# A change to a kernel

A Trainium2 kernel in Tile. Each change is traced through the code before it is run; then its result is given, and at the end why.

## The inputs

From the reference program:

~~~python
D_MODEL = 1024
BATCH = 1
SEQ = 256
DEPTH = 2
GLA_HEADS = 4
GLA_KEY = D_MODEL // 2
GLA_VAL = D_MODEL
GLA_DK = GLA_KEY // GLA_HEADS
GLA_DV = GLA_VAL // GLA_HEADS
GLA_GATE_RANK = 16
GLA_TAU = 16.0
GLA_CHUNK = 64
GLA_SPLITS = (GLA_KEY, GLA_KEY, GLA_VAL, GLA_VAL, GLA_GATE_RANK)
GLA_COLS = 2 * GLA_KEY + 2 * GLA_VAL + GLA_GATE_RANK
RWKV_DIM = D_MODEL // 2
RWKV_HEAD = 64
RWKV_HEADS = RWKV_DIM // RWKV_HEAD
RWKV_DECAY_RANK = 64
RWKV_A_RANK = 64
RWKV_G_RANK = 128
RWKV_SPLITS = (RWKV_DIM, RWKV_DECAY_RANK, RWKV_DIM, RWKV_DIM, RWKV_A_RANK, RWKV_G_RANK)
RWKV_COLS = 3 * RWKV_DIM + RWKV_DECAY_RANK + RWKV_A_RANK + RWKV_G_RANK
RWKV_LN_EPS = 64e-5
N_IN = GLA_COLS + RWKV_COLS + 2 * D_MODEL
FFN_DIM = ((8 * D_MODEL // 3 + 255) // 256) * 256
N_EXPERTS = 8
MOE_TOP_K = 2
MOE_FFN = 7 * D_MODEL // 2
N_DENSE = (DEPTH + 1) // 2
N_MOE = DEPTH // 2
NORM_EPS = 1e-6
kernel_name = 'hybrid_gla_rwkv7_moe_adaln'
~~~

The reference program's inputs, by name, type and shape:

~~~text
x: float32 [1, 256, 1024]
c: float32 [1, 1024]
w_ada: float32 [2, 1024, 6144]
b_ada: float32 [2, 6144]
ln1_g: float32 [2, 1024]
ln2_g: float32 [2, 1024]
w_in: float32 [2, 1024, 6928]
gla_alpha_up: float32 [2, 16, 512]
gla_alpha_b: float32 [2, 512]
gla_norm_g: float32 [2, 1024]
gla_w_o: float32 [2, 1024, 1024]
rwkv_mu: float32 [2, 1792]
rwkv_w0: float32 [2, 512]
rwkv_w2: float32 [2, 64, 512]
rwkv_a0: float32 [2, 512]
rwkv_a2: float32 [2, 64, 512]
rwkv_g2: float32 [2, 128, 512]
rwkv_k_k: float32 [2, 512]
rwkv_k_a: float32 [2, 512]
rwkv_r_k: float32 [2, 8, 64]
rwkv_lnx_g: float32 [2, 512]
rwkv_lnx_b: float32 [2, 512]
rwkv_w_o: float32 [2, 512, 1024]
w_out: float32 [2, 1024, 1024]
ffn_w1: float32 [1, 1024, 2816]
ffn_w3: float32 [1, 1024, 2816]
ffn_w2: float32 [1, 2816, 1024]
moe_router: float32 [1, 1024, 8]
moe_w1: float32 [1, 8, 1024, 3584]
moe_w3: float32 [1, 8, 1024, 3584]
moe_w2: float32 [1, 8, 3584, 1024]
lnf_g: float32 [1024]
~~~

## The kernel

This version passes the check below. Parts that the changes do not touch are left out, as marked.

~~~python
import math
from contextlib import ExitStack, nullcontext
import numpy as np
import concourse.bass as bass
import concourse.tile as tile
from concourse import mybir
F32 = mybir.dt.float32
F32R = mybir.dt.float32r
I32 = mybir.dt.int32
BF16 = mybir.dt.bfloat16
AF = mybir.ActivationFunctionType
ALU = mybir.AluOpType
AX = mybir.AxisListType
PSUM = bass.MemoryType.PSUM
P = 128
T = 256
D = 1024
KC = 8
L = 2
FFN = 2816
NF = FFN // P
MF = 3584
NJ = MF // 512
NE = 8
C_DECAY = 0.5 * math.exp(-0.5)
VEC = [("b_ada", 48), ("ln1", 8), ("ln2", 8), ("alpha_b", 4), ("norm_g", 8), ("mu", 14), ("w0", 4), ("a0", 4),
       ("k_k", 4), ("k_a", 4), ("r_k", 4), ("lnx_g", 4), ("lnx_b", 4)]
VOFF = {}
# ... lines 29 to 32 left out
NVEC = _o
XW = P + NE
CST = [("ident", 128), ("one", 1), ("blk", 128), ("amask", 128), ("iota", 128), ("rev", 8), ("trilx", 128)]
COFF = {}
# ... lines 37 to 40 left out
NCST = _o
NCST1 = COFF["trilx"][0]
GATE_SEQ = [("q", 0), ("k", 0), ("a", 0), ("a", 1), ("q", 1), ("k", 1), ("a", 2), ("a", 3), ("g", 0), ("g", 1),
            ("q", 2), ("k", 2), ("a", 4), ("a", 5), ("g", 2), ("g", 3), ("q", 3), ("k", 3), ("a", 6), ("a", 7),
            ("g", 4), ("g", 5), ("g", 6), ("g", 7)]
_A = [14 + n for n, (kind, _) in enumerate(GATE_SEQ) if kind == "a"]
PRE = [0, 1] + _A[:4]
NPRE = len(PRE)
def constants():
    c = np.zeros((P, NCST), np.float32)
    def put(n, a):
        c[:a.shape[0], COFF[n][0]:COFF[n][0] + a.shape[1]] = a
    i = np.arange(P)
    put("ident", np.eye(P))
    put("one", np.ones((P, 1)))
    put("blk", (i[:, None] // 64 == i[None, :] // 64).astype(np.float32))
    s, t = i[:, None] % 64, i[None, :] % 64
# ... lines 58 to 64 left out
def mtiles(w):
    k, m = w.shape[-2:]
    w = w.reshape(w.shape[:-2] + (k // P, P, m // P, P))
    n = w.ndim
    return np.transpose(w, tuple(range(n - 4)) + (n - 3, n - 2, n - 4, n - 1))
def cols(a):
    return np.swapaxes(a.reshape(a.shape[:-1] + (-1, P)), -1, -2)
def pack(inp):
# ... lines 73 to 93 left out
    t = np.stack([tl[n][:, :, i] for n, i in seq], 1)
    t = t.reshape(L, len(seq) // 2, 2, P, KC * P).transpose(0, 1, 3, 2, 4)
    o["win"] = np.ascontiguousarray(t).reshape(L, len(seq) // 2, P, 2048)
    w0 = np.stack([tl[n][0, :, i] for n, i in [seq[j] for j in PRE]], 2)
    o["win0"] = np.ascontiguousarray(w0.transpose(1, 0, 2, 3)).reshape(KC, P, NPRE * P)
# ... lines 99 to 104 left out
    o["alpha"] = f["gla_alpha_up"]
    def units(w, n):
        t = mtiles(w)
        l, _, m, k, _ = t.shape
        return np.ascontiguousarray(t.reshape(l, P, m // n, n, k * P).transpose(0, 2, 1, 3, 4)).reshape(
            l, m // n, P, n * k * P)
    o["wog"] = units(f["gla_w_o"], 2)
    o["wor"] = units(f["rwkv_w_o"], 4)
    o["wout"] = units(f["w_out"], 2)
    a, b = mtiles(f["ffn_w1"])[0], mtiles(f["ffn_w3"])[0]
    o["f13"] = np.ascontiguousarray(np.stack([a, b], 2).transpose(1, 0, 2, 3, 4)).reshape(NF, P, 2048)
# ... lines 116 to 124 left out
class K:
    def __init__(self, tc, A, ctx):
        self.tc, self.nc, self.A, self.ctx = tc, tc.nc, A, ctx
        self.cp = ctx.enter_context(tc.tile_pool(name="cp", bufs=1))
        self.ps = ctx.enter_context(tc.tile_pool(name="ps", bufs=1, space=PSUM))
        self.side = None
        self.late = []
        self.phase = 0
    def pj(self):
        return self.ps.tile([P, 512], F32, name="pj", bufs=3)
    def pc(self):
        return self.ps.tile([P, 512], F32, name="pc", bufs=2)
    def pg(self):
        return self.ps.tile([P, 512], F32, name="pg", bufs=2)
    def load_consts(self):
        nc, A, cp, st = self.nc, self.A, self.cp, self.st
        self.x = cp.tile([P, KC, T], F32, name="x")
        self.c = cp.tile([P, KC], F32, name="c")
        nc.sync.dma_start(self.c, A["cT"])
        nc.scalar.dma_start(self.x, A["xT"])
        self.vec = cp.tile([P, L, NVEC], F32, name="vec")
        nc.sync.dma_start(self.vec, A["vec"].rearrange("l p n -> p l n"))
        self.cst = cp.tile([P, NCST1], F32, name="cst")
        nc.scalar.dma_start(self.cst, A["cst"][:, :NCST1])
        self.bf = cp.tile([P, 2, P], BF16, name="bf")
        nc.gpsimd.memset(self.bf[:, 1], 1.0)
        self.router = cp.tile([P, KC * NE], F32, name="router")
        self.gmask = st.tile([P, P], I32, name="gmask")
        self.smask = st.tile([P, T], F32, name="smask")
        self.lnf = cp.tile([P, KC], F32, name="lnf")
        self.mod = [cp.tile([P, 48], F32, name=f"mod{l}") for l in range(L)]
        self.sbd = [st.tile([P, 4, P], F32, name=f"sbd{i}") for i in range(2)]
        for s in self.sbd:
            nc.gpsimd.memset(s, 0.0)
        self.att = st.tile([P, 2, P], F32, name="att0"), st.tile([P, 2, P], F32, name="att1")
        for a in self.att:
            nc.gpsimd.memset(a, 0.0)
        self.c32 = st.tile([P, KC, 32], F32, name="c32")
        sg = cp.tile([P, KC], F32, name="csg")
        nc.scalar.activation(sg, self.c, AF.Silu)
        nc.vector.tensor_copy(self.c32, sg[:, :, None].to_broadcast([P, KC, 32]))
    def load_late(self):
        nc, A = self.nc, self.A
        nc.scalar.dma_start(self.gmask, A["gmask"])
        nc.scalar.dma_start(self.smask, A["smask"])
        nc.scalar.dma_start(self.lnf, A["lnf"])
        nc.scalar.dma_start(self.router, A["router"])
        tri = self.cp.tile([P, P], F32, name="dg")
        nc.scalar.dma_start(tri, A["cst"][:, NCST1:])
        nc.vector.tensor_copy(self.bf[:, 0], tri)
    def k(self, n):
        a, b = COFF[n]
        return self.cst[:, a:b]
    def v(self, l, n, i=None):
        a, b = VOFF[n]
        if i is None:
            return self.vec[:, l, a:b]
        return self.vec[:, l, a + i:a + i + 1]
    def ahead(self):
        if self.todo:
            l, g, kc = self.todo.pop(0)
            w = self.st.tile([P, D], F32, name="araw", bufs=ARAW_BUFS)
            self.nc.sync.dma_start(w, self.A["wada"][l, kc * P:(kc + 1) * P, g * D:(g + 1) * D])
            self.units.append((l, g, kc, w))
    def pace(self, n):
        self.paced += n
        if self.paced >= PACE[self.phase]:
            self.paced -= PACE[self.phase]
            self.feed()
    def feed(self):
        nc = self.nc
        if self.late:
            self.late.pop(0)()
        if not self.units:
            self.ahead()
        if not self.units:
            return
        l, g, kc, w = self.units.pop(0)
        if kc == 0:
            self.acc = self.st.tile([P, D], F32, name="aacc", bufs=AACC_BUFS)
        acc = self.acc
        nc.gpsimd.tensor_tensor(w if kc else acc, w, self.c32[:, kc, 0:1].to_broadcast([P, D]), ALU.mult)
        if kc:
            nc.gpsimd.tensor_tensor(acc, acc, w, ALU.add)
        if kc == KC - 1:
            self.late = self.finish(l, g, acc)
        self.ahead()
    def finish(self, l, g, acc):
        nc = self.nc
        rows = []
        def sums():
            ps = self.ps.tile([P, 512], F32, name="ada")
            for j in range(4):
                nc.tensor.matmul(ps[32 * j:32 * j + 32, :T], self.k("one").to_broadcast([P, 32]),
                                 acc[:, j * T:(j + 1) * T], start=True, stop=True)
            rows.append(self.st.tile([P, T], F32, name="arows"))
            nc.scalar.activation(rows[0], ps[:, :T], AF.Copy)
        def turn():
            pt = self.ps.tile([P, 512], F32, name="ada")
            for b in range(2):
                nc.tensor.transpose(pt[:, b * P:(b + 1) * P], rows[0][:, b * P:(b + 1) * P], self.k("ident"))
            o = self.mod[l][:, g * 8:g * 8 + 8].rearrange("p (j b) -> p j b", j=4)
            a, _ = VOFF["b_ada"]
            nc.vector.tensor_tensor(
                o, pt[:, :T].rearrange("p (b j q) -> p j b q", b=2, j=4)[:, :, :, 0],
                self.vec[:, l, a + g * 8:a + g * 8 + 8].rearrange("p (j b) -> p j b", j=4), ALU.add)
            self.have = l * 6 + g
        return [sums, turn]
    def need(self, l, g):
        while self.have < l * 6 + g:
            if self.late:
                self.late.pop(0)()
            else:
                self.feed()
    def gain(self, l, which):
        self.need(l, 1 if which == 1 else 4)
        nc = self.nc
        A = self.cp.tile([P, KC], F32, name=f"gain{which}{l}")
        o = 8 if which == 1 else 32
        nc.vector.scalar_tensor_tensor(A, self.mod[l][:, o:o + 8], 1.0, self.v(l, f"ln{which}"), ALU.add, ALU.mult)
        sh = self.mod[l][:, 0:8] if which == 1 else self.mod[l][:, 24:32]
        return A, sh
    def stat_start(self):
        self.ss = self.pc()
    def stat(self, kc, pair=False, later=False):
        nc = self.nc
        sq = self.st.tile([P, T], F32, name="sq", bufs=2)
        nc.scalar.activation(sq, self.x[:, kc, :], AF.Square)
        if pair:
            if kc % 2 == 0:
                self.sq = sq
                return
            nc.vector.tensor_tensor(sq, sq, self.sq, ALU.add)
        def sums():
            for tt in range(2):
                nc.tensor.matmul(self.ss[:, tt:tt + 1], sq[:, tt * P:(tt + 1) * P], self.k("one"),
                                 start=kc < 2 - (not pair) and tt == 0, stop=kc == KC - 1, skip_group_check=True)
        if later:
            return sums
        sums()
    def rsq(self, src, n, scale=None, eps=None, floor=None):
        nc = self.nc
        w = self.cp.tile([P, 3, 16], F32, name="rsq", bufs=2)
        m, y, t = [w[:, i, :n] for i in range(3)]
        if floor is None:
            nc.vector.tensor_scalar(m, src, scale, eps, ALU.mult, ALU.add)
        else:
            nc.vector.tensor_scalar(m, src, floor, None, ALU.max)
        nc.vector.tensor_scalar(y.bitcast(I32), m.bitcast(I32), -0.5, float(0x5f200000), ALU.mult, ALU.add)
        for a, b in RSQ:
            nc.vector.tensor_tensor(t, y, y, ALU.mult)
            nc.vector.scalar_tensor_tensor(t, t, b, m, ALU.mult, ALU.mult)
            nc.vector.scalar_tensor_tensor(y, t, a, y, ALU.add, ALU.mult)
        return y
    def spread(self, out, cols):
        for tt in range(2):
            self.nc.tensor.matmul(out[:, tt * P:(tt + 1) * P], cols[tt], self.k("ident"), start=True, stop=True)
    def rstd(self):
        y = self.rsq(self.ss[:, :2], 2, 1.0 / D, 1e-6)
        rs = self.pc()[:, :T]
        self.spread(rs, [y[:, i:i + 1].to_broadcast([P, P]) for i in range(2)])
        return rs
    def split(self, src):
        nc = self.nc
        w = src.shape[-1]
        hi = self.st.tile([P, 512], F32R, name="hi", bufs=SPLIT_BUFS)
        lo = self.st.tile([P, 512], F32R, name="lo", bufs=SPLIT_BUFS)
        nc.scalar.activation(hi[:, :w], src, AF.Copy)
        nc.vector.tensor_tensor(lo[:, :w], src, hi[:, :w].bitcast(F32), ALU.subtract)
        return hi, lo
    def raw(self, ap, side=False):
        if side and self.side:
            w = self.side.tile([P, 2048], F32, name="raw2", bufs=4)
        else:
            w = self.st.tile([P, 2048], F32, name="raw", bufs=RAW_BUFS)
        if len(ap.shape) == 2:
            w = w[:, :ap.shape[1]]
        self.nc.sync.dma_start(w if len(ap.shape) == 2 else w.rearrange("p (a n) -> p a n", a=ap.shape[1]), ap)
        return w
    def project(self, w, act):
        nc = self.nc
        nk = w.shape[-1] // P
        self.pace(nk)
        o = self.pj()[:, :T]
        ah, al = act
        for g in range(0, nk, 4):
            hi, lo = self.split(w[:, g * P:(g + 4) * P])
            for i in range(4):
                kc = g + i
                s = slice(i * P, i * P + P)
                nc.tensor.matmul(o, hi[:, s], ah[:, kc, :], start=kc == 0, stop=False)
                nc.tensor.matmul(o, hi[:, s], al[:, kc, :], start=False, stop=False)
                nc.tensor.matmul(o, lo[:, s], ah[:, kc, :], start=False, stop=kc == nk - 1)
        return o
    def norm_split(self, kcs, gain, sh, rs, hh, hl, tmp):
        nc = self.nc
        for kc in kcs:
            t = tmp()
            nc.vector.scalar_tensor_tensor(t, self.x[:, kc, :], gain[:, kc:kc + 1], rs, ALU.mult, ALU.mult)
            nc.scalar.activation(hh[:, kc, :], t, AF.Identity, bias=sh[:, kc:kc + 1])
            nc.vector.scalar_tensor_tensor(hl[:, kc, :], t, sh[:, kc:kc + 1], hh[:, kc, :].bitcast(F32),
                                           ALU.add, ALU.subtract)
RSQ = ((1.68185903, -0.70388303), (1.5 + 4.755e-7, -0.5 - 1.585e-7))
RAW_BUFS = 3
HEAD = 2
WOUT = ((2, 'BT'), (3, 'TT'))
MOE_BUFS = 15
PLACES = [f"raw{i}" for i in range(6)] + ["acts", "late"] + [f"raw{i}" for i in range(6, MOE_BUFS)]
FIRST = ["acts", "late"] + [f"raw{i}" for i in (6, 7, 8, 4, 5, 12, 13, 14, 9, 10, 11, 2, 3, 1, 0)] + ["y"]
PACE = (18, 18, 18)
ARAW_BUFS = 2
AACC_BUFS = 2
SPLIT_BUFS = 5
R_BUFS = 6
G_BUFS = 9
SPLIT_MOE = 3
SUB = 1024
LOOK = 2
PRESPLIT = 3
DELAY = (2, 2, 4, 6, 6)
LAST = (1, 1, 2, 3, 3)
BACK = 6
SCATTER = (1, 2, 4, 5, 6, 7, 8, 9, 10, 11)
LOADS = {mybir.EngineType.SP}
ORDERED = {mybir.EngineType.PE, mybir.EngineType.DVE, mybir.EngineType.Activation}
def start(k, dp, hh, hl, tmp):
    nc, A = k.nc, k.A
    ps = k.rstd()
    rs = dp.tile([P, 512], F32, name="mis")[:, :T]
    nc.scalar.activation(rs, ps, AF.Copy)
    gain = k.cp.tile([P, KC], F32, name="gain10")
    ident, mod, b, ln = k.k("ident"), k.mod[0], k.v(0, "b_ada"), k.v(0, "ln1")
    slots = iter(("O", "UV", "BT", "TT", "AR", "BK", "vt"))
    acc = [k.pj() for _ in range(3)] + [k.pg() for _ in range(2)]
    wa, wi = {}, {}
    def load(a, i):
        if a == 0:
            w = dp.tile([P, 4096], F32, name="big")
            wa[a] = w[:, :2048], w[:, 2048:]
            for h in range(2):
                nc.sync.dma_start(wa[a][h], A["wad0"][a, h])
        elif a < 4:
            wa[a] = [k.raw(A["wad0"][a, h]) for h in range(2)]
        if i >= 0:
            for kc in (2 * i, 2 * i + 1):
                if kc < KC - 1:
                    wi[kc] = dp.tile([P, 2048], F32, name=next(slots))[:, :NPRE * P]
                    nc.sync.dma_start(wi[kc], A["win0"][kc])
                else:
                    wi[kc] = k.raw(A["win0"][kc])
    def scale(a):
        ps = k.ps.tile([P, 512], F32, name="ada")
        for h in range(2):
            for i in range(4):
                for j in range(4):
                    nc.tensor.matmul(ps[32 * j:32 * j + 32, :P], k.c32[:, 4 * h + i, :],
                                     wa[a][h][:, (4 * i + j) * P:(4 * i + j + 1) * P], start=h + i == 0,
                                     stop=h * i == 3)
        rows = k.st.tile([P, T], F32, name="arows")[:, :P]
        nc.scalar.activation(rows, ps[:, :P], AF.Copy)
        pt = k.ps.tile([P, 512], F32, name="ada")
        nc.tensor.transpose(pt[:, :P], rows, ident)
        for g in (1, 0):
            s = slice(8 * g + 2 * a, 8 * g + 2 * a + 2)
            nc.vector.tensor_tensor(mod[:, s], pt[:, 64 * g:64 * g + 64:32], b[:, s], ALU.add)
        s = slice(2 * a, 2 * a + 2)
        nc.vector.scalar_tensor_tensor(gain[:, s], mod[:, 8 + 2 * a:10 + 2 * a], 1.0, ln[:, s], ALU.add, ALU.mult)
        k.norm_split((2 * a, 2 * a + 1), gain, mod[:, 0:8], rs, hh, hl, tmp)
    def products(kc):
        for g in range(0, NPRE, 4):
            hi, lo = k.split(wi[kc][:, g * P:min(g + 4, NPRE) * P])
            for m in range(g, min(g + 4, NPRE)):
                o = acc[m // 2][:, m % 2 * T:m % 2 * T + T]
                q = slice((m - g) * P, (m - g + 1) * P)
                nc.tensor.matmul(o, hi[:, q], hh[:, kc, :], start=kc == 0 and m % 2 == 0, stop=False,
                                 skip_group_check=True)
                nc.tensor.matmul(o, hi[:, q], hl[:, kc, :], start=False, stop=False, skip_group_check=True)
                nc.tensor.matmul(o, lo[:, q], hh[:, kc, :], start=False, stop=kc == KC - 1, skip_group_check=True)
    load(0, -1)
    scale(0)
    for a in range(4):
# ... lines 406 to 409 left out
        products(2 * a + 1)
    return {i: acc[m // 2][:, m % 2 * T:m % 2 * T + T] for m, i in enumerate(PRE)}
def mixer(k, l):
    tc, nc, A = k.tc, k.nc, k.A
    ctx, loads = ExitStack(), ExitStack()
    dp = ctx.enter_context(tc.tile_pool(name=f"mix{l}", bufs=1, reuse_waits="tile"))
    loads.enter_context(tc.manual_schedule(engines=LOADS))
    def t1(w=T):
        return dp.tile([P, w], F32, name="t1" if w == T else f"t{w}", bufs=R_BUFS if w == T else 1)
    made = []
    def g1():
        return made.pop() if made else dp.tile([P, T], F32, name="g1", bufs=G_BUFS)
    V = lambda n, i: k.v(l, n, i)
    ident, blk = k.k("ident"), k.k("blk")
    sm = dp.tile([P, 1024], F32, name="sm")
    al = dp.tile([16, 512], F32, name="al")
    wpa = dp.tile([P, P], F32, name="wpa")
    dv = dp.tile([P, 26], F32, name="dv")
    hh = dp.tile([P, KC, T], F32R, name="hh")
    hl = dp.tile([P, KC, T], F32R, name="hl")
    pre = {} if l else start(k, dp, hh, hl, t1)
    W = {}
    def unit(u):
        if u not in W:
            W[u] = k.raw(A["win"][l, u])
        return W[u]
# ... lines 436 to 447 left out
    sgd = dp.tile([P, T], F32, name="sgd")
    pas = dp.tile([16, T], F32, name="pas")
    PC = dp.tile([P, 4, 4], F32, name="PC")
    O = dp.tile([P, 8, T], F32, name="O")
    big = dp.tile([P, 4096], F32, name="big")
    ff = dp.tile([P, 4, T], F32, name="ff")
    UV = dp.tile([P, 4, 8, 64], F32, name="UV")
    bv = dp.tile([P, 4, T], F32, name="bv")
    mis = dp.tile([P, 512], F32, name="mis")
    BT = dp.tile([P, 4, 512], F32, name="BT")
    TT = dp.tile([P, 32, 64], F32, name="TT")
    TW = dp.tile([P, 32, 32], F32, name="TW")
    zt = dp.tile([P, 240], F32, name="zt")
    AR = dp.tile([P, 4, 4, 2, 64], F32, name="AR")
# ... lines 462 to 465 left out
    ta = dp.tile([P, 8, T], F32, name="ta")
    gss = dp.tile([P, 8], F32, name="gss")
    made.append(g1())
    BK = dp.tile([P, 4, 4, 2, 64], F32, name="BK")
    vt = dp.tile([P, 2, 1024], F32, name="vt")
    act = (hh, hl)
    for i in [i for i in pre if i > 13]:
        nc.scalar.activation(ta[:, GATE_SEQ[i - 14][1]], pre.pop(i), AF.Tanh, scale=0.5)
    def tile_of(i):
        w = unit(i // 2)
        return w[:, (i % 2) * 1024:(i % 2) * 1024 + 1024]
    def proj(i):
        return pre.pop(i) if i in pre else k.project(tile_of(i), act)
    def shift(ps, i):
        o = t1()
        nc.scalar.activation(o, ps, AF.Identity, scale=omu[:, i:i + 1])
        nc.vector.scalar_tensor_tensor(o[:, 1:], ps[:, :T - 1], V("mu", i), o[:, 1:], ALU.mult, ALU.add)
        return o
    wdad = shift(proj(0), 12)
# ... lines 485 to 490 left out
    for kc in range(KC):
# ... lines 492 to 494 left out
        nc.tensor.matmul(pap[:16, :T], lo[:, s], hh[:, kc, :], start=False, stop=kc == KC - 1)
    nc.scalar.activation(pas, pap[:16, :T], AF.Copy)
    PP, IP, AI, KK = [big[:, i * 1024:(i + 1) * 1024].rearrange("p (h t) -> p h t", h=4) for i in range(4)]
    for hp in range(2):
# ... lines 499 to 521 left out
    ch = lambda a: a.rearrange("p (c t) -> p c t", c=4)
    def head_sums(ps, ht, sq):
        for tt in range(2):
            nc.tensor.matmul(ps[:, tt * 8 + 2 * ht:tt * 8 + 2 * ht + 2], sq[:, tt * P:(tt + 1) * P], blk[:, ::64],
                             start=ht == 0 and tt == 0, stop=ht == 3, skip_group_check=True)
    def head_cols(y, to):
        nc.scalar.activation(to.rearrange("p (i n) -> p i n", n=64), y[:, :, None].to_broadcast([P, 16, 64]), AF.Copy)
        return lambda ht: [to[:, (tt * 8 + 2 * ht) * 64:(tt * 8 + 2 * ht + 2) * 64] for tt in range(2)]
    pss = k.pc()
    def turned(vs, ht):
        pv = k.pc()
        for c in range(4):
            nc.tensor.transpose(pv[0:64, c * P:(c + 1) * P], vs[:, c * 64:(c + 1) * 64], ident)
        nc.scalar.activation(UV[0:64, :, 2 * ht:2 * ht + 2, :].rearrange("p c h v -> p c (h v)"),
                             pv[0:64].rearrange("p (c n) -> p c n", c=4), AF.Copy)
    vs = None
    for ht in range(4):
# ... lines 539 to 571 left out
    AT = dp.tile([P, 32, P], F32, name="big")
    am = k.k("amask")[:, None, :].to_broadcast([P, 4, P])
    for ht in range(4):
        for par in range(2):
# ... lines 576 to 580 left out
            nc.vector.tensor_tensor(AT[:, 2 * ht + par:32:8, :], pa_.rearrange("p (c n) -> p c n", c=4), am, ALU.mult)
        pt = k.pc()
        for c in range(4):
            nc.tensor.transpose(pt[:, c * P:(c + 1) * P], BK[:, ht, c].rearrange("p a t -> p (a t)"), ident)
        nc.scalar.activation(BT[:, :, ht * P:(ht + 1) * P], pt.rearrange("p (c n) -> p c n", c=4), AF.Copy)
    Z = dp.tile([P, 32, 32], F32, name="ff")
    nc.gpsimd.memset(TT[96:128, :, 0:32], 0.0)
    for q in range(2):
        s = slice(64 + 32 * q, 96 + 32 * q)
        nc.vector.transpose(Z[s], AT[s, :, 32 * q:32 * q + 32].rearrange("p m t -> p t m"))
    for s in range(1, 31):
        n = 31 - s
        zz = zt[64:128, :n * s].rearrange("p (t j) -> p t j", j=s)
        nc.vector.tensor_tensor(zz, Z[64:128, s + 1:, s:s + 1].to_broadcast([64, n, s]),
                                Z[64:128, s:s + 1, 0:s].to_broadcast([64, n, s]), ALU.mult)
        nc.vector.tensor_tensor(Z[64:128, s + 1:, 0:s], Z[64:128, s + 1:, 0:s], zz, ALU.add)
    nc.vector.memset(Z[64:128].rearrange("p t s -> p (t s)")[:, ::33], 1.0)
# ... lines 598 to 600 left out
    for half in range(2):
# ... lines 602 to 606 left out
        nc.scalar.activation(TW[96:128, half * 16:half * 16 + 16, :],
                             pw[96:128].rearrange("p (m s) -> p m s", m=16), AF.Copy)
    for half in range(2):
        pw = k.pc()
# ... lines 611 to 614 left out
        nc.scalar.activation(TT[64:96, half * 16:half * 16 + 16, 32:64],
                             pw[64:96].rearrange("p (m s) -> p m s", m=16), AF.Copy)
    Y = dp.tile([P, 4, T], F32, name="TW")
    PCb = lambda p, c: PC[64 * p:64 * p + 64, :, c:c + 1].to_broadcast([64, 4, 64])
    for c in range(4):
        S, Sn = k.sbd[c % 2], k.sbd[(c + 1) % 2]
# ... lines 621 to 625 left out
        for h in range(8):
            nc.tensor.matmul(px[64:128, h * 64:h * 64 + 64], AT[0:64, c * 8 + h, 0:64], UV[0:64, c, h, :],
                             start=c == 0 and h == 0, stop=True, skip_group_check=True)
        xs = mis
        nc.scalar.activation(xs[64:128], px[64:128], AF.Copy)
        pu = k.pc()
        for h in range(8):
# ... lines 633 to 635 left out
        if c < 3:
# ... lines 637 to 642 left out
            for p in range(2):
# ... lines 644 to 646 left out
                if c:
                    nc.vector.tensor_tensor(o, blkp, S[s, :, 64 * p:64 * p + 64], ALU.add)
                    nc.vector.tensor_tensor(o, o, PCb(p, c), ALU.mult)
                else:
                    nc.vector.tensor_tensor(o, blkp, PCb(p, c), ALU.mult)
        py = k.pc()
# ... lines 653 to 656 left out
        for h in range(8):
            ht, p = h // 2, h % 2
            nc.tensor.matmul(py[64 * p:64 * p + 64, ht * 64:ht * 64 + 64], UV[:, c, h, :], AT[:, c * 8 + h, 64:128],
                             start=c == 0 and ht == 0, stop=True, skip_group_check=True)
        nc.scalar.activation(Y[:, :, c * 64:c * 64 + 64], py[:, :T].rearrange("p (h t) -> p h t", h=4), AF.Copy)
    yhl = dp.tile([P, 8, T], F32R, name="AR")
    yh, yl = yhl[:, 0:4], yhl[:, 4:8]
# ... lines 664 to 673 left out
    for ht in range(4):
# ... lines 675 to 680 left out
        nc.vector.tensor_tensor(u, u, pg[:, :T], ALU.mult)
        nc.scalar.activation(yh[:, ht], u, AF.Copy)
        nc.vector.tensor_tensor(yl[:, ht], u, yh[:, ht].bitcast(F32), ALU.subtract)
    def values(half):
# ... lines 685 to 696 left out
        for tt in range(2):
            nc.scalar.activation(vt[:, tt, half * 512:half * 512 + 512], pv[tt], AF.Copy)
    def decays():
        e, zb = O[:, 0:4], O[:, 4:8]
# ... lines 701 to 715 left out
    def decay(h):
        eb, enb = g1(), g1()
        nc.scalar.activation(eb, lb[:, h], AF.Exp, scale=1.0 / 16)
        nc.scalar.activation(enb, lb[:, h], AF.Exp, scale=-1.0 / 16)
        return eb, enb
    def head(qp, eb):
        qe = g1()
        nc.vector.scalar_tensor_tensor(qe, qp, float(128 ** -0.5), eb, ALU.mult, ALU.mult)
        return qe
    def head2(h, kp, qe, eb, enb):
        ke = g1()
        nc.vector.tensor_tensor(ke, kp, enb, ALU.mult)
        kd = g1()
        nc.vector.tensor_tensor(ch(kd), ch(ke), ch(eb)[:, :, 63:64].to_broadcast([P, 4, 64]), ALU.mult)
        yield
        att = k.att[h % 2]
        pa_ = k.pg()
        for p in range(2):
            q = slice(p * P, p * P + P)
            nc.tensor.matmul(pa_[:, q], ke[:, q], qe[:, q], start=True, stop=True)
        nc.vector.copy_predicated(att, k.gmask[:, None, :].to_broadcast([P, 2, P]),
                                  pa_[:, :T].rearrange("p (a n) -> p a n", a=2))
        pt = k.pg()
        for p in range(2):
            q = slice(p * P, p * P + P)
            nc.tensor.transpose(pt[:, q], kd[:, q], ident)
        kdt = g1()
        nc.scalar.activation(kdt, pt[:, :T], AF.Copy)
        yield
        pk = [k.pg(), k.pg()]
# ... lines 746 to 749 left out
        Ss = [g1()]
        nc.scalar.activation(Ss[0], pk[0][:, :T], AF.Copy)
        for c, o in ((1, pk[1][:, :T]), (2, pk[0][:, T:])):
            S = g1()
# ... lines 754 to 757 left out
        for d in range(2):
            vs = slice(h * T + d * P, h * T + d * P + P)
            for p in range(2):
                nc.tensor.matmul(po[:, d * T + p * P:d * T + p * P + P], vt[:, p, vs], att[:, p, :],
                                 start=d == 0 and p == 0, stop=False, skip_group_check=True)
            for c in range(1, 4):
                nc.tensor.matmul(po[:, d * T + c * 64:d * T + c * 64 + 64], Ss[c - 1][:, d * P:(d + 1) * P],
                                 qe[:, c * 64:c * 64 + 64], start=False, stop=True, skip_group_check=True)
        po3 = po.rearrange("p (d t) -> p d t", d=2)
        nc.scalar.activation(O[:, 2 * h:2 * h + 2], po3, AF.Copy)
        pq = k.pg()
        sq = g1(), g1()
# ... lines 770 to 773 left out
        for tt in range(2):
            nc.tensor.matmul(pq[:, tt:tt + 1], sq[0][:, tt * P:(tt + 1) * P], k.k("one"), start=tt == 0, stop=True,
                             skip_group_check=True)
        nc.vector.tensor_copy(gss[:, 2 * h:2 * h + 2], pq[:, :2])
    def gate(i, pg):
        u = g1()
        nc.scalar.activation(u, pg, AF.Tanh, scale=0.5)
        nc.vector.scalar_tensor_tensor(u, u, 1.0, pg, ALU.add, ALU.mult)
        nc.vector.tensor_tensor(O[:, i], u, O[:, i], ALU.mult)
# ... lines 783 to 786 left out
    for n, (kind, i) in enumerate(GATE_SEQ):
        if (kind, i) == ("q", 2):
            values(1)
        if kind == "a" and not l and 14 + n in PRE:
            continue
        ps = proj(14 + n)
        for g in list(heads.values()):
            next(g, None)
        if kind == "q":
            qes[i] = head(ps, ebs[i][0])
        elif kind == "k":
            heads[i] = head2(i, ps, qes[i], *ebs[i])
            next(heads[i])
            if i < 3:
                ebs[i + 1] = decay(i + 1)
        elif kind == "a":
            nc.scalar.activation(ta[:, i], ps, AF.Tanh, scale=0.5)
        else:
            for _ in heads.pop(i // 2, ()):
                pass
            gate(i, ps)
    oh = dp.tile([P, 8, T], F32R, name="BK")
    ol = dp.tile([P, 8, T], F32R, name="vt")
    gsr = k.rsq(gss, 8, 1.0 / 256, 1e-5)
    for h in range(4):
        pb = k.pg()
        k.spread(pb, [gsr[:, 2 * h + tt:2 * h + tt + 1].to_broadcast([P, P]) for tt in range(2)])
        for d in range(2):
            i = 2 * h + d
            u = g1()
            nc.vector.scalar_tensor_tensor(u, O[:, i], V("norm_g", i), pb[:, :T], ALU.mult, ALU.mult)
            nc.scalar.activation(oh[:, i], u, AF.Copy, scale=0.5)
            nc.vector.scalar_tensor_tensor(ol[:, i], u, 0.5, oh[:, i].bitcast(F32), ALU.mult, ALU.subtract)
    for i in range(8):
        if i % 2 == 0:
            w = k.raw(A["wog"][l, i // 2])
        py = k.project(w[:, (i % 2) * 1024:(i % 2) * 1024 + 1024], (oh, ol))
        nc.vector.scalar_tensor_tensor(ta[:, i], ta[:, i], 1.0, py, ALU.add, ALU.mult)
    mh = dp.tile([P, 8, T], F32R, name="BK")
    ml = dp.tile([P, 8, T], F32R, name="vt")
    late = {}
    for u, n in WOUT:
        late[u] = dp.tile([P, 2048], F32, name=n)
        nc.sync.dma_start(late[u], A["wout"][l, u])
    for i in range(8):
        gb = k.project(tile_of(38 + i), act)
# ... lines 833 to 836 left out
        py = k.project(w[:, (i % 4) * 512:(i % 4) * 512 + 512], (yh, yl))
        nc.vector.scalar_tensor_tensor(tb, tb, 1.0, py, ALU.add, ALU.mult)
        nc.vector.tensor_tensor(tb, tb, ta[:, i], ALU.add)
        nc.scalar.activation(mh[:, i], tb, AF.Copy, scale=0.5)
        nc.vector.scalar_tensor_tensor(ml[:, i], tb, 0.5, mh[:, i].bitcast(F32), ALU.mult, ALU.subtract)
    if l == 0:
# ... lines 843 to 845 left out
    for i in range(8):
        if i % 2 == 0:
            w = late[i // 2] if i // 2 in late else k.raw(A["wout"][l, i // 2])
            k.need(l, 2)
            if i == 0 and l:
                tail = early(k, l)
        po = k.project(w[:, (i % 2) * 1024:(i % 2) * 1024 + 1024], (mh, ml))
        nc.vector.scalar_tensor_tensor(k.x[:, i], po, k.mod[l][:, 16 + i:17 + i], k.x[:, i], ALU.mult, ALU.add)
        if i == 0 and not l:
            k.stat_start()
        for f in pend:
            f()
        pend = [f for f in (k.stat(i, i < 6, True), l and (lambda i=i: tail(i))) if f]
    with tc.manual_schedule(engines={mybir.EngineType.PE}) if l else nullcontext():
        for f in pend:
            f()
    ctx.close()
def ffn(k, l):
    tc, nc, A = k.tc, k.nc, k.A
    with tc.tile_pool(name="ffn", bufs=1, reuse_waits="tile") as dp:
        k.side = dp
        t1 = lambda: dp.tile([P, T], F32, name="t1", bufs=6)
        hh = dp.tile([P, KC, T], F32R, name="hh")
        hl = dp.tile([P, KC, T], F32R, name="hl")
        gain, sh = k.gain(l, 2)
        rs = k.rstd()
        k.norm_split(range(KC), gain, sh, rs, hh, hl, t1)
        acc = [k.pc(), k.pg(), k.pc(), k.pg()]
        pend = []
        def second(f, a, w2):
            ah, al = a
            for m in range(8):
                if m % 4 == 0:
                    hi, lo = k.split(w2[:, m * P:(m + 4) * P])
                o = acc[m // 2][:, (m % 2) * T:(m % 2) * T + T]
                s = slice((m % 4) * P, (m % 4) * P + P)
                nc.tensor.matmul(o, hi[:, s], ah, start=f == 0 and m % 2 == 0, stop=False, skip_group_check=True)
                nc.tensor.matmul(o, hi[:, s], al, start=False, stop=False, skip_group_check=True)
                nc.tensor.matmul(o, lo[:, s], ah, start=False, stop=f == NF - 1, skip_group_check=True)
        for f in range(NF):
# ... lines 886 to 893 left out
            ah = dp.tile([P, T], F32R, name="ah", bufs=3)
            al = dp.tile([P, T], F32R, name="al", bufs=3)
            nc.scalar.activation(ah, u, AF.Copy)
            nc.vector.tensor_tensor(al, u, ah.bitcast(F32), ALU.subtract)
            if pend:
                second(*pend.pop())
            k.pace(8)
            pend.append((f, (ah, al), w2[:, (f % 2) * 1024:(f % 2) * 1024 + 1024]))
        second(*pend.pop())
        for m in range(8):
            o = acc[m // 2][:, (m % 2) * T:(m % 2) * T + T]
            nc.vector.scalar_tensor_tensor(k.x[:, m], o, k.mod[l][:, 40 + m:41 + m], k.x[:, m], ALU.mult, ALU.add)
        k.stat_start()
# ... lines 907 to 909 left out
def moe(k, l, out):
    tc, nc, A = k.tc, k.nc, k.A
    ctx = ExitStack()
    dp = ctx.enter_context(tc.tile_pool(name="moe", bufs=1, reuse_waits="tile"))
    sp = ctx.enter_context(tc.tile_pool(name="moew", bufs=1, reuse_waits="tile"))
    ident = k.k("ident")
    th = dp.tile([P, 2, D], F32R, name="th")
    tl = dp.tile([P, 2, D], F32R, name="tl")
    order = []
    for e in range(NE):
        for j in range(NJ):
            order += [(e, j, 0), (e, j, 1)]
            if e or j:
                order.append((e, j - 1, 2) if j else (e - 1, NJ - 1, 2))
    order.append((NE - 1, NJ - 1, 2))
    order = [o + (h,) for o in order for h in range(2)]
    todo, blocks = list(order), []
    once = {n: sp.tile([P, 2048], F32, name=n) for n in PLACES}
    once["y"] = dp.tile([P, 2048], F32, name="y")
    slots = list(FIRST)
    def fetch(most=MOE_BUFS):
        while todo and len(blocks) < most:
            n = slots.pop(0)
            w = once.pop(n) if n in once else sp.tile([P, 2048], F32, name=n)
            e, j, b, h = todo[0]
            nc.sync.dma_start(w, A["moe"][e, j, b][:, h * 2048:(h + 1) * 2048])
            blocks.append((w, todo.pop(0)))
            if n[:3] == "raw":
                slots.append(n)
    def split(eng=nc.vector):
        w, at = blocks[0]
        q = len(part)
        s = slice(q * SUB, (q + 1) * SUB)
        hi, lo = [sp.tile([P, SUB], F32R, name=n, bufs=SPLIT_MOE) for n in ("hi", "lo")]
        nc.scalar.activation(hi, w[:, s], AF.Copy)
        eng.tensor_tensor(lo, w[:, s], hi.bitcast(F32), ALU.subtract)
        ready.append((hi, lo, at + (q,)))
        part.append(q)
        if len(part) == 2048 // SUB:
            part.clear()
            blocks.pop(0)
            fetch()
    held = {}
    def parts(n, kind=F32):
        if n not in held:
            held[n] = sp.tile([P, 4, 512], kind, name=n)
        return held[n]
    turns = [0, 0]
    def room():
        turns[0] += 1
        return parts("late")[:, turns[0] % 3]
    part = []
    ready = []
    fetch(len(FIRST))
    iota, rev = k.k("iota"), k.k("rev")
    R = dp.tile([P, 10, 2, NE], F32, name="R")
    sc = dp.tile([P, 6, 2, 1], F32, name="sc")
    lg, comb, posm, tmp = R[:, 7], R[:, 6], R[:, 8], R[:, 9]
    mask = dp.tile([P, 2, NE], BF16, name="mask")
    cnt = dp.tile([P, 1], F32, name="cnt")
    cnti = dp.tile([P, 1], I32, name="cnti")
    oh = []
    def choose():
# ... lines 973 to 978 left out
        for i in range(2):
# ... lines 980 to 983 left out
            nc.vector.tensor_reduce(cm, cand, AX.X, ALU.max)
            nc.vector.tensor_tensor(o, cand, cm.to_broadcast([P, 2, NE]), ALU.is_equal)
            oh.append(o)
            if i == 0:
# ... lines 988 to 992 left out
    def place():
        pp = k.pj()
        tri, one = k.bf[:, 0], k.bf[:, 1]
        nc.tensor.matmul(pp[:, 0:NE], tri, mask[:, 0], start=True, stop=True)
        nc.tensor.matmul(pp[:, NE:2 * NE], tri, mask[:, 1], start=True, stop=False)
        nc.tensor.matmul(pp[:, NE:2 * NE], one, mask[:, 0], start=False, stop=True)
        nc.tensor.matmul(pp[:, 2 * NE:3 * NE], one, mask[:, 0], start=True, stop=False)
        nc.tensor.matmul(pp[:, 2 * NE:3 * NE], one, mask[:, 1], start=False, stop=True)
        nc.vector.tensor_scalar(posm, mask, -1e4, 1e4, ALU.mult, ALU.add)
        return pp
    def rows_of(c, y, lo=False):
        n = 3 if c < 2 else 2
        s = slice(c * 384, c * 384 + n * P)
        for tt in range(2):
            x = k.xT[tt][c][:, :n * XW].rearrange("p (i c) -> p i c", i=n)[:, :, :P]
            h, l = [t[:, tt, s].rearrange("p (i c) -> p i c", i=n) for t in (th, tl)]
            if not lo:
                nc.scalar.activation(h, x, AF.Copy, scale=y[:, tt:tt + 1])
            else:
                nc.vector.scalar_tensor_tensor(l, x, y[:, tt:tt + 1], h.bitcast(F32), ALU.mult, ALU.subtract)
    def weigh(pp):
        e2, den = sc[:, 2], sc[:, 3]
        nc.vector.tensor_tensor(e2, sc[:, 1], sc[:, 0], ALU.subtract)
        nc.scalar.activation(e2, e2, AF.Exp)
        nc.vector.tensor_reduce(cnt, pp[:, 2 * NE:3 * NE], AX.X, ALU.max)
        nc.vector.tensor_copy(cnti, cnt)
        nc.vector.tensor_scalar(den, e2, 1.0, None, ALU.add)
        nc.vector.reciprocal(den, den)
        nc.vector.tensor_tensor(e2, e2, den, ALU.mult)
        nc.vector.tensor_tensor(comb, oh[0], den.to_broadcast([P, 2, NE]), ALU.mult)
        nc.vector.tensor_tensor(tmp, oh[1], e2.to_broadcast([P, 2, NE]), ALU.mult)
        nc.vector.tensor_tensor(comb, comb, tmp, ALU.add)
    def experts(base):
        if base:
            io = parts("late")[:, 3, :P]
            nc.vector.tensor_scalar(io, iota, float(base), None, ALU.add)
        else:
            io = iota
        clock, tasks = [0], []
        def after(ticks, f):
            tasks.append((clock[0] + ticks, f))
            tasks.sort(key=lambda t: t[0])
        def tick():
            clock[0] += 1
            while tasks and tasks[0][0] <= clock[0]:
                tasks.pop(0)[1]()
        def slots_of(pair):
            Pm = dp.tile([P, 2, 2, P], F32R, name="Pm", bufs=2)
            for i in range(2):
                for tt in range(2):
                    nc.vector.tensor_scalar(Pm[:, tt, i], io, posm[:, tt, 2 * pair + i:2 * pair + i + 1], None,
                                            ALU.is_equal)
            gs = dp.tile([P, 2], F32, name="gs", bufs=2)
            return Pm, gs, []
        def back(pair, Pm, gs, PT):
# ... lines 1048 to 1054 left out
            PT.append(dp.tile([P, 512], F32R, name="PT", bufs=2))
            pt = k.pg()
            for i in range(2):
                for tt in range(2):
                    nc.tensor.transpose(pt[:, (2 * i + tt) * P:(2 * i + tt + 1) * P], Pm[:, tt, i].bitcast(F32), ident)
            nc.scalar.activation(PT[0], pt, AF.Copy)
        def gather(Pm, kc, xh, xl, bank=k.pg):
            pg = bank()[:, :T]
            sh = k.sh[:, kc:kc + 1]
            for z, src in enumerate((th, tl)):
                for tt in range(2):
                    nc.tensor.matmul(pg, src[:, tt, kc * P:(kc + 1) * P], Pm[:, tt].rearrange("p a b -> p (a b)"),
                                     start=z + tt == 0, stop=z * tt == 1)
            nc.scalar.activation(xh[:, kc], pg, AF.Identity, bias=sh)
            nc.vector.scalar_tensor_tensor(xl[:, kc], pg, sh, xh[:, kc].bitcast(F32), ALU.add, ALU.subtract)
        if base:
            blocks.clear()
            todo[:] = order
            fetch()
        def pieces(e, j, b):
            for h in range(2):
                for q in range(2048 // SUB):
                    while blocks and len(ready) <= LOOK:
                        split()
                    hi, lo, at = ready.pop(0)
                    assert at == (e, j, b, h, q)
                    yield (h * 2048 + q * SUB) // 512, hi, lo
                    tick()
        def up(e, j, b, p):
            q = slice(e % 2 * P, e % 2 * P + P)
            for o, hi, lo in pieces(e, j, b):
                for z in range(SUB // 512):
                    kc = o + z
                    s = slice(z * 512, z * 512 + 512)
                    nc.tensor.matmul(p, xh[:, kc, q], hi[:, s], start=kc == 0, stop=False)
                    nc.tensor.matmul(p, xl[:, kc, q], hi[:, s], start=False, stop=False)
                    nc.tensor.matmul(p, xh[:, kc, q], lo[:, s], start=False, stop=kc == KC - 1)
        def down(e, j, py, act):
            ah, al = act
            if j == 0:
                py += [k.pc(), k.pc()]
            for o, hi, lo in pieces(e, j, 2):
                for n in range(2):
                    for z in range(SUB // 1024):
                        c = o // 2 + z
                        s = slice(z * 1024 + n * 512, z * 1024 + n * 512 + 512)
                        nc.tensor.matmul(py[n], ah[:, c], hi[:, s], start=j == 0 and c == 0, stop=False)
                        nc.tensor.matmul(py[n], al[:, c], hi[:, s], start=False, stop=False)
                        nc.tensor.matmul(py[n], ah[:, c], lo[:, s], start=False, stop=j == NJ - 1 and c == 3)
        def hidden(ph):
# ... lines 1105 to 1108 left out
            def gate():
                nc.scalar.activation(u, ph[0], AF.Silu)
            def product():
                nc.vector.tensor_tensor(u, u, ph[1], ALU.mult)
            def turn():
                pt.append(k.pg())
                for z in range(4):
                    nc.tensor.transpose(pt[0][:, z * P:(z + 1) * P], u[:, z * P:(z + 1) * P], ident)
            def high():
                nc.scalar.activation(ah, pt[0], AF.Copy)
            def rest():
                nc.vector.tensor_tensor(al, pt[0], ah.bitcast(F32), ALU.subtract)
            pt = []
            return act, (gate, product, turn, high, rest)
        def scatter(py, gate, PT, i, bank=k.pg):
            y2 = dp.tile([P, 2, D], F32R, name="y")
            yh, yl = y2[:, 0], y2[:, 1]
            PTe = PT[0][:, i * T:(i + 1) * T]
            pds = {}
            def rows(n):
                s = slice(n * 512, n * 512 + 512)
                nc.scalar.activation(yh[:, s], py[n], AF.Identity, scale=gate)
                nc.vector.scalar_tensor_tensor(yl[:, s], py[n], gate, yh[:, s].bitcast(F32), ALU.mult, ALU.subtract)
            def product(m):
                pd = pds[m] = bank()
                for z in range(2):
                    s = slice((m + z) * P, (m + z + 1) * P)
                    nc.tensor.matmul(pd[:, z * T:(z + 1) * T], yh[:, s], PTe, start=True, stop=False)
                    nc.tensor.matmul(pd[:, z * T:(z + 1) * T], yl[:, s], PTe, start=False, stop=True)
            def add(m):
                pd = pds.pop(m)
                for z in range(2):
                    nc.vector.scalar_tensor_tensor(k.x[:, m + z], pd[:, z * T:(z + 1) * T],
                                                   k.mod[l][:, 40 + m + z:41 + m + z], k.x[:, m + z], ALU.mult, ALU.add)
# ... lines 1143 to 1146 left out
        def gains():
            names = [slots.pop(0) for _ in range(2)]
            dg, o = [sp.tile([P, 2048], F32, name=n) for n in names]
            slots.extend(names)
            for kc in range(KC):
                nc.gpsimd.tensor_tensor(dg[:, kc * P:(kc + 1) * P], ident, k.lnf[:, kc:kc + 1].to_broadcast([P, P]),
                                        ALU.mult)
            return dg, o
        def finish(steps, dg, o):
            k.stat_start()
            sqs, xT = {}, {}
            def square(m, n=1):
                sqs[m] = room()
                nc.scalar.activation(sqs[m][:, :n * T], k.x[:, m:m + n].rearrange("p a t -> p (a t)"), AF.Square)
                if n == 2:
                    nc.gpsimd.tensor_tensor(sqs[m][:, :T], sqs[m][:, :T], sqs[m][:, T:], ALU.add)
            def stat(m):
                for tt in range(2):
                    nc.tensor.matmul(k.ss[:, tt:tt + 1], sqs[m][:, tt * P:(tt + 1) * P], k.k("one"),
                                     start=m + tt == 0, stop=m == KC - 1, skip_group_check=True)
            def turn(m):
                for tt in range(2):
                    if m % 4 == 0:
                        xT[m // 4, tt] = next(banks)()
                    nc.tensor.matmul(xT[m // 4, tt][:, m % 4 * P:(m % 4 + 1) * P], k.x[:, m, tt * P:(tt + 1) * P],
                                     dg[:, m * P:(m + 1) * P], start=True, stop=True)
            r0, r1, p0, a0, p2, a2, p4, a4, p6, a6 = steps
            for f in (r0, r1, p0, p2, p4, p6, a0):
                f()
            banks = iter((lambda: k.ps.tile([P, 512], F32, name="ada"), k.pj, k.pg, k.pg))
            square(0, 2)
            turn(0)
            turn(1)
            a2()
            square(2, 2)
            turn(2)
            turn(3)
            stat(0)
            a4()
            square(4, 2)
            turn(4)
            stat(2)
            a6()
            square(6)
            square(7)
            stat(4)
            stat(6)
            stat(7)
            turn(5)
            turn(6)
            turn(7)
            y = k.rsq(k.ss[:, :2], 2, 1.0 / D, 1e-6)
            for (h, tt), b in sorted(xT.items()):
                s = slice(tt * D + h * 512, tt * D + h * 512 + 512)
                if tt:
                    nc.vector.tensor_scalar(o[:, s], b, y[:, tt:tt + 1], None, ALU.mult)
                else:
                    nc.scalar.activation(o[:, s], b, AF.Copy, scale=y[:, tt:tt + 1])
                (nc.scalar if h and not tt else nc.sync).dma_start(out[tt, :, h * 512:(h + 1) * 512], o[:, s])
        pend = None
        with tc.manual_schedule(engines=ORDERED):
            nxt = [dp.tile([P, KC, T], F32R, name=n) for n in ("xh", "xl")]
# ... lines 1209 to 1229 left out
            for e in range(NE):
# ... lines 1231 to 1233 left out
                for j in range(NJ):
# ... lines 1235 to 1245 left out
                    if i == 1 and e < NE - 1:
# ... lines 1247 to 1249 left out
                        if j == NJ - 1:
                            nxt = [dp.tile([P, KC, T], F32R, name=n) for n in ("xh", "xl")]
# ... lines 1252 to 1272 left out
def early(k, l):
# ... lines 1274 to 1277 left out
    pr = k.cp.tile([P, KC, NE], F32, name="wg")
    k.lgs = k.cp.tile([P, NE], F32, name="lgs")
    k.part = k.cp.tile([P, 2, NE], F32, name="part")
# ... lines 1281 to 1283 left out
    nc.tensor.matmul(pb[:, :KC * NE], k.k("one").to_broadcast([P, P]), pr.rearrange("p k e -> p (k e)"), start=True,
                     stop=True)
    nc.vector.tensor_reduce(k.lgs, pb[:, :KC * NE].rearrange("p (k e) -> p e k", k=KC), AX.X, ALU.add)
    k.xT = [[k.pg(), k.pc(), k.ps.tile([P, 512], F32, name="ada")], [k.pg(), k.pc(), k.pj()]]
    k.ss = k.xT[0][2][:, 400:402]
    def tile_(kc):
        dg = k.cp.tile([P, XW], F32, name="dg")
# ... lines 1291 to 1293 left out
        for tt in range(2):
# ... lines 1295 to 1300 left out
            elif kc == 5:
                t = k.cp.tile([P, NE], F32, name="lgt", bufs=2)
# ... lines 1303 to 1306 left out
    def logit(tt, b, n):
        return k.xT[tt][b][:, :n * XW].rearrange("p (i c) -> p c i", i=n)[:, P:]
    return tile_
def program(tc, A, dbg=None):
    ctx = ExitStack()
    with ctx:
        k = K(tc, A, ctx)
        nc = k.nc
        def dump(n):
            if dbg and n in dbg:
                nc.sync.dma_start(A[n], k.x)
            return dbg and dbg[-1] == n
        with tc.tile_pool(name="st", bufs=1) as k.st:
# ... lines 1320 to 1340 left out
def kernel(**inputs):
# ... lines 1342 to 1345 left out
    A = {}
    for n, a in arrays.items():
        A[n] = nc.dram_tensor(n, a.shape, mybir.dt.from_np(a.dtype), kind="ExternalInput").ap()
    A["out"] = nc.dram_tensor("out", (2, P, D), F32, kind="ExternalOutput").ap()
# ... lines 1350 to 1354 left out
~~~

## The check

Each version is built for the chip and then run in the instruction-level simulator with its race detector on. The run must end, and the outputs must be finite and agree with the reference within bounds. A version can fail by a data race, a semaphore race, a deadlock, NaN or inf, wrong values, a read of memory that it has not written, or a refusal by the build. The simulator fills memory that was never written with NaN and refuses most reads of bytes that still belong to an earlier tile. Tile gives a tile its slot at its first write; tiles of one tag take their slots in the order in which the code first writes them, while other ready work may be reordered; a deadlock over slots is found when the kernel is built. The race detector takes semaphore waits and drains, with what follows from them, as order. Queue order serves between TensorE's matmuls and transposes, except in the row-tile case below; on another engine it does not order a compute instruction's write after an earlier compute instruction's read, whatever the distance. It also counts as data races, when nothing orders them, two engines on one PSUM bank and 32-partition quadrant, reads included; two matmuls from different row tiles of one tiling mode into one bank and quadrant; and two Pool instructions in which different Q7 cores both read or both write the same 16 partitions, the cores being counted from each operand's start partition. A wait on an engine's compute instruction covers its earlier compute instructions. Most reads of SBUF or PSUM bytes last written under another tensor's name are refused, padding included.

## Change 1, to the kernel above

~~~diff
--- before.py
+++ after.py
@@ -181,7 +181,7 @@
             return self.vec[:, l, a:b]
         return self.vec[:, l, a + i:a + i + 1]
     def ahead(self):
-        if self.todo:
+        while self.todo and len(self.units) < ARAW_BUFS:
             l, g, kc = self.todo.pop(0)
             w = self.st.tile([P, D], F32, name="araw", bufs=ARAW_BUFS)
             self.nc.sync.dma_start(w, self.A["wada"][l, kc * P:(kc + 1) * P, g * D:(g + 1) * D])
@@ -194,42 +194,37 @@
     def feed(self):
         nc = self.nc
         if self.late:
-            self.late.pop(0)()
+            return self.late.pop(0)()
         if not self.units:
             self.ahead()
         if not self.units:
             return
         l, g, kc, w = self.units.pop(0)
         if kc == 0:
-            self.acc = self.st.tile([P, D], F32, name="aacc", bufs=AACC_BUFS)
-        acc = self.acc
-        nc.gpsimd.tensor_tensor(w if kc else acc, w, self.c32[:, kc, 0:1].to_broadcast([P, D]), ALU.mult)
-        if kc:
-            nc.gpsimd.tensor_tensor(acc, acc, w, ALU.add)
+            self.acc = self.ps.tile([P, 512], F32, name="ada")
+        for j in range(4):
+            nc.tensor.matmul(self.acc[32 * j:32 * j + 32, :T], self.c32[:, kc, :], w[:, j * T:(j + 1) * T],
+                             start=kc == 0, stop=kc == KC - 1)
         if kc == KC - 1:
-            self.late = self.finish(l, g, acc)
+            self.late = self.finish(l, g, self.acc)
         self.ahead()
     def finish(self, l, g, acc):
         nc = self.nc
         rows = []
-        def sums():
-            ps = self.ps.tile([P, 512], F32, name="ada")
-            for j in range(4):
-                nc.tensor.matmul(ps[32 * j:32 * j + 32, :T], self.k("one").to_broadcast([P, 32]),
-                                 acc[:, j * T:(j + 1) * T], start=True, stop=True)
+        def copy():
             rows.append(self.st.tile([P, T], F32, name="arows"))
-            nc.scalar.activation(rows[0], ps[:, :T], AF.Copy)
+            nc.scalar.activation(rows[0], acc[:, :T], AF.Copy)
         def turn():
-            pt = self.ps.tile([P, 512], F32, name="ada")
+            pt = acc[:, T:]
             for b in range(2):
                 nc.tensor.transpose(pt[:, b * P:(b + 1) * P], rows[0][:, b * P:(b + 1) * P], self.k("ident"))
             o = self.mod[l][:, g * 8:g * 8 + 8].rearrange("p (j b) -> p j b", j=4)
             a, _ = VOFF["b_ada"]
             nc.vector.tensor_tensor(
-                o, pt[:, :T].rearrange("p (b j q) -> p j b q", b=2, j=4)[:, :, :, 0],
+                o, pt.rearrange("p (b j q) -> p j b q", b=2, j=4)[:, :, :, 0],
                 self.vec[:, l, a + g * 8:a + g * 8 + 8].rearrange("p (j b) -> p j b", j=4), ALU.add)
             self.have = l * 6 + g
-        return [sums, turn]
+        return [copy, turn]
     def need(self, l, g):
         while self.have < l * 6 + g:
             if self.late:
@@ -331,9 +326,8 @@
 MOE_BUFS = 15
 PLACES = [f"raw{i}" for i in range(6)] + ["acts", "late"] + [f"raw{i}" for i in range(6, MOE_BUFS)]
 FIRST = ["acts", "late"] + [f"raw{i}" for i in (6, 7, 8, 4, 5, 12, 13, 14, 9, 10, 11, 2, 3, 1, 0)] + ["y"]
-PACE = (18, 18, 18)
-ARAW_BUFS = 2
-AACC_BUFS = 2
+PACE = (10, 22, 15)
+ARAW_BUFS = 4
 SPLIT_BUFS = 5
 R_BUFS = 6
 G_BUFS = 9
~~~

### Trace

1. Hunks in order.
 - `ahead`: `if` becomes `while self.todo and len(self.units) < ARAW_BUFS`. It touches SBUF tag `araw` and its SP loads.
 - `feed`: a pending `late` entry now uses up the whole call. The Pool multiply and add into `aacc` are replaced by four matmuls into a PSUM tile of tag `ada`, held over eight feeds.
 - `finish`: `sums` becomes `copy` (Activation reads `acc[:, :T]`). `turn` transposes into `acc[:, T:]` instead of a new `ada` tile.
 - Constants: `PACE` is (10, 22, 15), `ARAW_BUFS` is 4, and `AACC_BUFS` is gone.

2. `ahead`, slots. On a first call with empty `units`, four tiles a0..a3 are loaded and `len(self.units)` is 4. A feed pops a0, issues its matmuls and calls `ahead` with length 3. That writes a4, which takes a0's slot. Could a4's load wait on something coded after it? Its release condition is the four matmuls on a0, which the code writes before `self.ahead()`. On a middle trip, a(n+4) waits for the matmuls on a(n), again already written. At the end `todo` is empty and the loop stops. SP is ordered in the mixer by `manual_schedule(engines=LOADS)`, so a waiting load holds later SP loads. What it waits for is earlier in code and needs only earlier loads, so no cycle arises.

3. SBUF space. `aacc` had 2 x 1024 x 4 = 8192 bytes per partition and disappears. `araw` grows by 2 x 1024 x 4 = 8192 bytes in the same pool `st`. The net change is zero. PSUM tags remain pj 3, pc 2, pg 2, ada 1, which is 8 banks.

4. Operands of the new matmul. `self.c32[:, kc, :]` is [128, 32] F32 and `w[:, j * T:(j + 1) * T]` is [128, 256] F32. The output `self.acc[32 * j:32 * j + 32, :T]` is 32 partitions starting at 0, 32, 64 or 96, with 256 fp32 columns, half a bank. K is 128, so all four share the full row span and differ only in column tile. The different-row-tile collision does not arise. `c32` is written whole in `load_consts` by `nc.vector.tensor_copy(self.c32, ...)`, and `w` whole by its DMA.

5. Does `start=kc == 0` in one quadrant wipe another's sum? The Trainium skill's PSUM page gives the zero region as the 2 KiB bank times the quadrants the matmul writes. Here j=0 clears quadrant 0 only, and j=1 clears quadrant 1 only. On kc=0 each quadrant is cleared once and overwritten. On kc=3 all four have start false and add. On kc=7 stop is set on each. Between feeds, PE works on other groups, but they are in other banks, because `acc` owns the single `ada` bank. The partial sums survive.

6. Values. Row 32j+r of `acc` holds the sum over kc and k of silu(c)[k] * wada[k, jT+t]. The old code formed the product sum on Pool and then summed partitions through a ones matmul, which is the same number up to rounding. After transposing, `pt[t, b*128 + 32j + r]` is the value for column j*256 + b*128 + t. `"p (b j q) -> p j b q"` at q=0 lands in `o` at (j, b), which is mod column 8g + 2j + b. That agrees with the 128-column packing of `mod`. `pt` is a 256-column slice, so b=2, j=4, q=32 divides exactly.

7. `copy` and `turn` share one bank. Could Activation's read collide with PE's transpose write? The transpose takes `rows[0]` as input, which is the output of that Activation read, so it must wait for its completion. The first transpose can therefore not start while `acc[:, :T]` is still being read. The copy itself follows the kc=7 matmuls through its read of `acc`. The Vector read of `pt` follows both transposes, and no later PE write into the bank is made until the tile is released. If the transposes clear the bits of columns 0..255, that data is no longer needed. Both halves b=0 and b=1 are written for all 128 partitions before the read, and `copy` reads 128 partitions by 256 columns, all written by j=0..3.

8. Waits removed with the old block. The Pool instructions on `w` and `acc` are gone, so the old release of `araw` by Pool becomes release by PE, tracked by Tile as an access to `w`. `arows` is still written by Activation and read by PE. Its next write waits for the old transposes by slot release.

9. Can a second group's `acc` be first written while the first is unfinished? After kc=7, `self.late = [copy, turn]`. The next feed returns after `copy`, the next after `turn`, and only the third reaches kc=0. `need` also drains `late` before feeding. So first writes of `ada` tiles come in order, each after the predecessor's last reader has been coded.

10. Other holders of `ada` while a group is open. `scale` in `start` takes two per call, and that precedes all projections of mixer 0; the printed part of `start` paces nothing. `early` takes `k.ps.tile(... name="ada")` for `k.xT[0][2]` and keeps it into `moe`. If a group were still open there, `early`'s tile would wait for a `turn` coded later, a possible cycle. So the feeds must be counted.

11. Work: groups 0 and 1 of layer 0 come from `scale`, leaving 4 + 6 = 10 groups. Each takes 8 units plus 2 late calls, 100 feeds. Taking the phases as mixer 0, ffn 0, mixer 1 (the assignment is in left-out lines):
 - Mixer 0 projects 46 - 6 = 40 input tiles (14 + 24 + 8, less `PRE`) at 8, then 64 for wog, 32 for wor, 64 for wout: 480. At 10 that is at least 48 feeds.
 - Ffn: 22 trips with `k.pace(8)` and two up-projections of 8: 24 each, 528. At 22 that is 24 feeds.
 - Mixer 1 before wout: 46 x 8 + 64 + 32 = 464. At 15 that is at least 30 feeds.
 The sum is at least 102, against 100 needed. The last `turn` is called before `early`, by a margin of at least two. The old numbers, (480 + 528 + 464) / 18, gave 81 for 80 units, so the count is consistent with the passing code's design.

12. Intermediate demands. `need(0, 2)` at wout comes after at least (480 - 64) / 10 = 41 feeds, while layer 0 ends at 40. At mixer 1's start at least 72 feeds have given seven groups, through (1, 2), so `gain(1, 1)` is satisfied. Even a shortfall would be met by `need` itself, in code order. `early` partly, `values`, `program` and ffn's inner lines are left out, so extra paces there are unseen; they could only raise the count.

13. `moe`'s last use of `ada` in `banks` follows `rows_of` reading `k.xT`. No feed is left by then, as `todo` is empty.

14. Weighing. No certain fault was met. The riskiest new access is the long-held `ada` bank against `early`'s tile of the same tag; the feed total of at least 102 against 100 closes it, with some lines left out. The bank shared by `copy` and `turn` is closed by `rows[0]` being the transposes' input. The forecast is a pass.

Verdict before the run: it passes the check (chance of passing: 85 in 100).

### Result

The version passed the check. It also gave the right result on a Trainium2 chip.

## Why change 1 passed

A near version deadlocked:

~~~text
DeadlockException: Deadlock detected!
Tile ada_1906 (needed by I-1907, InstMatmult from kernel.py::220) is waiting for a slot of tag 'ada' (without tag= or offset=, a tile's tag is its name) of pool 'ps' (bufs=1); all of that tag's slots are held by ada_1857.
Tile arows_2380 (needed by I-2381, InstActivation from kernel.py::216) is waiting for a slot of tag 'arows' (without tag= or offset=, a tile's tag is its name) of pool 'st' (bufs=1); all of that tag's slots are held by arows_1855.
[cut]
~~~

From that version to this one:

~~~diff
--- before.py
+++ after.py
@@ -195,5 +195,5 @@
         nc = self.nc
         if self.late:
-            self.late.pop(0)()
+            return self.late.pop(0)()
         if not self.units:
             self.ahead()
@@ -216,5 +216,5 @@
             nc.scalar.activation(rows[0], acc[:, :T], AF.Copy)
         def turn():
-            pt = self.ps.tile([P, 512], F32, name="ada")
+            pt = acc[:, T:]
             for b in range(2):
                 nc.tensor.transpose(pt[:, b * P:(b + 1) * P], rows[0][:, b * P:(b + 1) * P], self.k("ident"))
@@ -222,5 +222,5 @@
             a, _ = VOFF["b_ada"]
             nc.vector.tensor_tensor(
-                o, pt[:, :T].rearrange("p (b j q) -> p j b q", b=2, j=4)[:, :, :, 0],
+                o, pt.rearrange("p (b j q) -> p j b q", b=2, j=4)[:, :, :, 0],
                 self.vec[:, l, a + g * 8:a + g * 8 + 8].rearrange("p (j b) -> p j b", j=4), ALU.add)
             self.have = l * 6 + g
@@ -327,5 +327,5 @@
 PLACES = [f"raw{i}" for i in range(6)] + ["acts", "late"] + [f"raw{i}" for i in range(6, MOE_BUFS)]
 FIRST = ["acts", "late"] + [f"raw{i}" for i in (6, 7, 8, 4, 5, 12, 13, 14, 9, 10, 11, 2, 3, 1, 0)] + ["y"]
-PACE = (12, 22, 18)
+PACE = (10, 22, 15)
 ARAW_BUFS = 4
 SPLIT_BUFS = 5
~~~

The bank most easily lost is `ada`, with one slot, because the change keeps `self.acc` in it over eight feeds. `return self.late.pop(0)()` keeps it right: no `kc == 0` matmul of the next group is written until `copy` and `turn` have each used a feed. `pt = acc[:, T:]` means `turn` needs no second slot. `need` also drains `late` first.

The near version lacks both. One feed ran `copy` and then opened the next group's accumulator, likely `ada_1857`. The following feed ran `turn`, whose own tile `ada_1906` the message names at line 220, which by the diff's hunk header is the transpose. That slot frees only after the next group's own `copy`. That `copy` writes `arows_2380`, but `arows_1855` is still held until the blocked transposes read it, which closes the cycle. The pairing of ids with groups is likely; the tags and holders are in the message.

The deciding rule comes from the checker: tiles of one tag are first written in code order, and a slot frees after its tile's last access. The earlier kernel also popped `late` without returning, but its accumulator lay in SBUF as `aacc`, and each `ada` tile of `sums` and `turn` was read out within its own closure.

Either line without the other was not run.

The trace in hindsight. The forecast was right. Step 9 decided it: `late` is drained before a third feed reaches `kc == 0`. Step 7 covers the bank that `copy` and `turn` share. The recount, of the projections and ffn's `k.pace(8)` alone, gives 48, 24 and 30 feeds, 102 against the 100 of step 11. Step 11's comparison with the old pace is weaker than it reads: after 80 units the old code still needed two feeds for the last `sums` and `turn`, 82 against the 81 counted there, so it does not by itself support the count. Step 11's phase assignment, the ffn projections and the initial `todo` rest on left-out lines, as does step 13's order of `rows_of` before `banks`. Step 9 did not spell out the `arows` half of the cycle that the near version met. The pass settles step 10's doubt about `early` for this build, and the correct chip result supports the values of steps 5 and 6.

To carry over. When a change keeps a one-slot PSUM tile open across calls, check that every deferred closure of the previous group is written before the next group's first write, and that no closure asks for another tile of that tag meanwhile.
